# A change to a kernel

A Trainium2 kernel in raw Bass. Each change is traced through the code before it is run; then its result is given, and at the end why.

## The inputs

From the reference program:

~~~python
D_MODEL = 2048
BATCH = 1
SEQ = 256
DEPTH = 1
CONV_CH = 1024
CONV_K = 31
N_HEADS = 8
QK_NOPE = 128
QK_ROPE = 64
V_HEAD = 128
QK_HEAD = QK_NOPE + QK_ROPE
Q_LORA = 768
KV_LORA = 512
ATTN_CH = N_HEADS * V_HEAD
MIX_WIDTH = CONV_CH + ATTN_CH
IN_COLS = 2 * CONV_CH + Q_LORA + KV_LORA + QK_ROPE
ROPE_THETA = 10000.0
Q_BLOCK = 128
D_FF = ((8 * D_MODEL // 3 + 255) // 256) * 256
EPS = 1e-6
POOL_WIDTH = D_MODEL // 2
POOL_WINDOWS = (2, 4, 8, 16)
POOL_GROUP = POOL_WIDTH // len(POOL_WINDOWS)
LRU_WIDTH = D_MODEL // 2
LRU_HEADS = 8
LRU_HEAD_DIM = LRU_WIDTH // LRU_HEADS
CONV_WIDTH = 4
LRU_C = 8.0
MIX_WIDTH_2 = POOL_WIDTH + LRU_WIDTH
IN_PROJ_WIDTH = POOL_WIDTH + 2 * LRU_WIDTH
PEER_HEADS = 8
PEER_N_KEYS = 128
PEER_N_EXPERTS = PEER_N_KEYS * PEER_N_KEYS
PEER_D_KEY = 256
PEER_HALF = PEER_D_KEY // 2
PEER_TOPK = 16
PEER_CHUNK = 128
_drawn_inputs = setup_inputs
def setup_inputs(seed=0):
    out = dict(first_inputs(seed))
    for name, value in second_inputs(seed + 1).items():
        if name != "x":
            out[name + "_2"] = value
    return out
def setup_inputs(seed=0):
    import zlib
    import numpy as np
    out = dict(_drawn_inputs(seed))
    spreads = {}
    factors = {'conv_ln_b': 3.154,
     'norm1_g_2': 3.928,
     'pool_b_2': 7.617,
     'pool_scale_2': 18.987,
     'conv_b_2': 12.506,
     'gate_a_b_2': 64.0,
     'gate_x_b_2': 50.406,
     'norm2_g_2': 30.272,
     'norm_f_g_2': 7.851}
    for name, (base, spread) in spreads.items():
        noise = np.random.default_rng([zlib.crc32(name.encode()), seed]).standard_normal(out[name].shape)
        drawn = base * np.exp(spread * noise) if base else spread * noise
        out[name] = __import__('jax').numpy.asarray(drawn.astype(out[name].dtype))
    for name, factor in factors.items():
        out[name] = (out[name] * factor).astype(out[name].dtype)
    return out
~~~

## The kernel

This version passes the check below. Parts that the changes do not touch are left out, as marked.

~~~python
from contextlib import ExitStack
import numpy as np
import concourse.bass as bass
from concourse import mybir
ALU = mybir.AluOpType
ACT = mybir.ActivationFunctionType
AX = mybir.AxisListType
F32 = mybir.dt.float32
F32R = mybir.dt.float32r
I32 = mybir.dt.int32
U32 = mybir.dt.uint32
P = 128
S = 256
TT = S // P
D = 2048
DT = D // P
CONV_CH = 1024
CT = CONV_CH // P
CONV_K = 31
HEADS = 8
NOPE, ROPE, VH = 128, 64, 128
QK = NOPE + ROPE
QLT = 768 // P
KVT = 512 // P
# ... lines 25 to 28 left out
SCALE = float(QK) ** -0.5
MASKED = -1e30
POOL_WINDOWS = (2, 4, 8, 16)
WMAX = max(POOL_WINDOWS)
# ... lines 33 to 36 left out
TOPK = 16
# ... lines 38 to 40 left out
HROWS = PH * TOPK
# ... lines 42 to 57 left out
ROW_AT = {what: j for j, what in enumerate(ROW_ORDER)}
# ... lines 59 to 61 left out
    before, uses, count, plan = {}, {}, {}, []
# ... lines 63 to 72 left out
        before[b] = (user, count[user])
    return plan
ROW_PLAN = row_buffers()
RING = 4
UNIT = 2048
KU = 8
CG = 256
# ... lines 80 to 86 stand in the diff
            ("keys", 2, False), ("out2", 16, True)]
    unit, piece, plain, free, loads = {}, {}, {}, [], []
    n_piece = n_plain = 0
    for name, n, split in seq:
        unit[name], piece[name], plain[name] = len(free), n_piece, n_plain
        for _ in range(n):
# ... lines 93 to 95 left out
                free.append((True, n_piece))
            else:
                n_plain += 1
# ... lines 99 to 105 stand in the diff
ADDED = ("post", "postf", "n2")
LATE = ("ffn", "n1", "n2")
SPLITS = {"in1": 0, "out1": 4, "ffn": 8, "in2": 16, "out2": 24}
# ... lines 109 to 116 left out
def param_columns():
    at, col = {}, 0
# ... lines 119 to 123 left out
def build(nc, A, out):
    PC, NPARAM = param_columns()
    n_param_dmas = sum(len(t) for t in PARAM_TILES)
    with ExitStack() as ctx:
        def sem(name):
            return ctx.enter_context(nc.semaphore(name))
        base = -(-nc.sbuf_base // 64) * 64
        place = {}
        at = base
# ... lines 133 to 136 left out
        def sb(name, region, start, shape, dt=F32):
            return nc.alloc_sbuf_tensor_at(name, shape, dt, offset=place[region] + 4 * start)
        raw = sb("raw", "raw", 0, [P, RING, UNIT])
        whi = sb("whi", "whi", 0, [P, 4, KU, P], F32R)
        wlo = sb("wlo", "wlo", 0, [P, 4, KU, P], F32R)
        x_split = sb("x_split", "xhi", 0, [P, DT, 2, S], F32R)
        xhi, xlo = x_split[:, :, 0, :], x_split[:, :, 1, :]
        res = sb("res", "res", 0, [P, DT, S])
        tmp = sb("tmp", "tmp", 0, [P, DT, S])
        mix = sb("mix", "mix", 0, [P, DT, S])
# ... lines 147 to 154 left out
        ident = keep("ident", [P, P])
        ones = keep("ones", [P, P])
        rotT = keep("rotT", [P, P])
# ... lines 158 to 161 left out
        rstd = keep("rstd", [P, S])
        small = keep("small", [P, 64])
        x_stat = keep("x_stat", [P, 6])
        halfpi = keep("halfpi", [P, 1])
# ... lines 166 to 177 left out
        conv_a = sb("conv_a", "arena", 0, [P, CT, S])
        conv_u = sb("conv_u", "arena", 2048, [P, CT, CPAD + S])
        q_lat = sb("q_lat", "arena", 4336, [P, QLT, S])
# ... lines 181 to 193 stand in the diff
        hhi, hlo = h_split[:, :, 0, :], h_split[:, :, 1, :]
        silu = sb("silu", "arena", 2 * HCH * S, [P, 2, S])
        hid = sb("hid", "arena", 2 * HCH * S + 2 * S, [P, 2, S])
        LPAD = LCONV - 1
# ... lines 198 to 222 left out
        sc = [sb(f"sc{t}", "xhi", t * 2 * PH * NKEY, [P, PH, 2, NKEY]) for t in range(TT)]
# ... lines 224 to 233 left out
        pl_all = ctx.enter_context(nc.psum_tensor("pl", [P, 2048], F32))
        pg_all = ctx.enter_context(nc.psum_tensor("pg", [P, 2048], F32))
        pl = [pl_all[:, n * 512:(n + 1) * 512] for n in range(4)]
        pg = [pg_all[:, n * 512:(n + 1) * 512] for n in range(4)]
# ... lines 238 to 244 left out
        pos_in = sem("pos_in")
        slot_full = [sem(f"slot_full{n}") for n in range(RING)]
# ... lines 247 to 251 left out
        plain_used = sem("plain_used")
        x_hi = sem("x_hi")
        x_lo = sem("x_lo")
        const_ready = sem("const_ready")
        par_T = sem("par_T")
        par_ready = sem("par_ready")
# ... lines 258 to 267 left out
        norm_sum = sem("norm_sum")
        norm_inv = sem("norm_inv")
        norm_rstd = sem("norm_rstd")
        norm_out = sem("norm_out")
        in1_ready = sem("in1_ready")
        u_ready = sem("u_ready")
        conv_step = sem("conv_step")
        mean_sum = sem("mean_sum")
        centred = sem("centred")
        conv_silu = sem("conv_silu")
        q_ready = sem("q_ready")
        kv_ready = sem("kv_ready")
        freq_done = sem("freq_done")
        trig_arg = sem("trig_arg")
        trig_ready = sem("trig_ready")
# ... lines 283 to 288 stand in the diff
        exp_ready = sem("exp_ready")
        prob_ready = sem("prob_ready")
        pT_done = sem("pT_done")
        pT_ready = sem("pT_ready")
        o_done = sem("o_done")
        o_ready = sem("o_ready")
# ... lines 295 to 367 left out
        def landed(unit):
            return 16 * LOADS[unit]
        def sq_count(n, t4):
            return sum(8 if m in WIDE else -(-k // 4) for m, k in NORMS[:n]) + t4 + 1
        def tiles_before(n):
            return sum(k for m, k in NORMS[:n] if m not in LATE)
        def two_tiles(a, g, i=None):
            return a[:, 2 * g:2 * g + 2, :] if i is None else a[:, bass.ds(i * 4 + 2 * g, 2), :]
        def col(name, t=0, n=1):
            return par[:, PC[name] + t:PC[name] + t + n]
        def conv_tap(k, c):
            return col("conv_w_lo", k * CT + c) if k < 16 else col("conv_w_hi", (k - 16) * CT + c)
        def plain(unit, *shape):
            n = int(np.prod(shape))
            v = raw[:, unit % RING, 0:n]
# ... lines 383 to 389 stand in the diff
            return UNIT0[name] + 2 * (g - first)
        block = ctx.enter_context(nc.Block())
        @block.sync
        def _(sp):
            for t in range(TT):
                sp.dma_start(xin[:, t, :], A["x"][0, t * P:(t + 1) * P, :]).then_inc(x_in[t], 16)
            def slot_free(unit, i=None, step=0):
                if unit < RING:
                    return
                split, count = FREE[unit - RING]
                s = w_lo if split else plain_used
                if i is None:
                    sp.wait_ge(s, count)
                else:
                    sp.wait_ge(s, i * step + (count - step))
            def split_unit(unit, src, k=KU):
                dst = raw[:, unit % RING, 0:k * CG].rearrange("p (k c) -> p k c", k=k)
                sp.dma_start(dst, src).then_inc(slot_full[unit % RING], 16)
            def block_of(w, k0, k, cols, c=CG):
                return w[0, k0 * P:(k0 + k) * P, cols:cols + c].rearrange("(k p) c -> p k c", p=P)
# ... lines 410 to 426 left out
            for t, tile in enumerate(PARAM_TILES):
                r = 0
                for name, rows in tile:
                    if name == "conv_w_lo":
                        src = A["conv_w"][0, 0:16, :]
                    elif name == "conv_w_hi":
                        src = A["conv_w"][0, 16:CONV_K, :]
                    else:
                        src = A[name][0]
                        if len(src.shape) == 1:
                            src = src.rearrange("(a n) -> a n", a=1)
                    flat = src.rearrange("a n -> (a n)").rearrange("(r c) -> r c", c=P)
                    sp.dma_start(prow[r:r + rows, t, :], flat).then_inc(par_in, 16)
# ... lines 440 to 442 left out
            sp.dma_start(angle[:].bitcast(I32), A["positions"].broadcast_to([P, S])).then_inc(pos_in, 16)
            for n in range(2, len(IN1_COLS)):
                group(UNIT0["in1"] + 2 * n, A["w_in"], IN1_COLS[n])
            u = UNIT0["kraw"]
            slot_free(u)
            c = 2 * CONV_CH + (QLT + KVT) * P
# ... lines 449 to 454 stand in the diff
                w = plain(u, QLT // 2, 2 * QK)
                for a in range(2):
# ... lines 457 to 467 stand in the diff
                groups(UNIT0[f"down{j}"], 4, [(A["w_down"], a * CG, 2 * CG, t0, n // 2) for a in range(2)])
            for m in range(4):
                u = UNIT0["in2a"] + m
                slot_free(u)
# ... lines 472 to 474 left out
            for n, w in enumerate(("gate_a_w_2", "gate_x_w_2")):
                u = UNIT0["gates"] + n
                slot_free(u)
                sp.dma_start(plain(u, 8, P), A[w][0].rearrange("h p c -> p h c")).then_inc(slot_full[u % RING], 16)
            for n in range(8, 12):
                if n == 11:
                    u = UNIT0["pool"]
                    slot_free(u)
                    sp.dma_start(plain(u, 4, 2, 2 * P), A["pool_w_2"][0].rearrange("g (k p) c -> p g k c", p=P))\
                        .then_inc(slot_full[u % RING], 16)
                group(in2_unit(n), A["w_in_2"], IN2_COLS[n])
            for n, w in enumerate(("peer_keys1_2", "peer_keys2_2")):
                u = UNIT0["keys"] + n
                slot_free(u)
                sp.dma_start(plain(u, PH, P), A[w][0].rearrange("h p c -> p h c")).then_inc(slot_full[u % RING], 16)
            groups(UNIT0["out2"], 4, [(A["w_out_2"], j * CG, 2 * CG, 0, KU) for j in range(2)])
            sp.wait_ge(lru_y, 8)
            sp.dma_start(gain_d[:], A["norm2_g_2"].broadcast_to([P, D])).then_inc(zgain_in, 16)
# ... lines 493 to 512 left out
            def link(ins):
                steps[0] += 1
                ins.then_inc(const_step, 1)
                pool.wait_ge(const_step, steps[0])
# ... lines 517 to 579 left out
        def _(pe):
# ... lines 581 to 605 left out
            def norm_total(n, sq):
                tiles = NORMS[n][1]
                if n:
                    pe.wait_ge(norm_inv, n)
                for t in range(tiles):
                    if t % 4 == 0:
                        pe.wait_ge(norm_sq, sq_count(n, t // 4))
                    last = mm(pnorm, ones[:], sq[:, t, :], start=(t == 0), stop=(t == tiles - 1))
                last.then_inc(norm_sum, 1)
# ... lines 615 to 659 left out
            def two_groups(piece, arriving, name, apart=True):
# ... lines 661 to 677 left out
                for q in range(4):
                    n = piece + q
                    pe.wait_ge(w_lo, n + 1)
                    for x in range(KU):
                        last = mm(pl[q][:, 0:S], wlo[:, n % 4, x, :], x_split[:, x, 0, :], start=False, stop=False,
                                  skip_group_check=True)
# ... lines 684 to 693 left out
            pe.wait_ge(par_ready, 1)
            pe.wait_ge(xn_ready, 8)
            for j in range(2):
                pe.wait_ge(in1_ready, j + 1)
                group(PIECE0["in1"] + 4 * j, PAIRS[j], arriving="in1", apart=False)
# ... lines 699 to 704 stand in the diff
            pe.wait_ge(slot_full[u % RING], landed(u))
            pe.wait_ge(in1_ready, 14)
            for t in range(DT):
# ... lines 708 to 741 stand in the diff
                for a in range(2):
                    for t in range(KVT):
                        mm(pl[n][:, a * S:(a + 1) * S], w[:, t, a, 0:NOPE], kv_lat[:, t, :], start=(t == 0), stop=(t == KVT - 1))
                if n == 2:
                    pe.wait_ge(kv_ready, 4)
                for tt in range(TT):
                    for t in range(KVT):
# ... lines 749 to 793 stand in the diff
            wide_total("post")
            pairs = 0
            for c, (t0, n) in enumerate(CHUNKS):
# ... lines 797 to 956 left out
        def _(act):
            activation = nc.scalar.activation
            def copy(o, i):
                return nc.scalar.activation(o, i, ACT.Copy)
            def four(bank):
                return bank[:].rearrange("p (a b) -> p a b", a=4)
            def two(bank):
                return bank[:].rearrange("p (a b) -> p a b", a=2)
            def norm_squares(n, src, sq):
                tiles = NORMS[n][1]
                for t in range(0, tiles, 4):
                    e = min(t + 4, tiles)
                    activation(sq[:, t:e, :], src[:, t:e, :], ACT.Square).then_inc(norm_sq, 1)
            def norm_root(n):
                act.wait_ge(norm_inv, n + 1)
                if n:
                    act.wait_ge(norm_out, tiles_before(n))
                activation(rstd[:], invms[:], ACT.Sqrt).then_inc(norm_rstd, 1)
            def weights_hi(unit, piece, k=KU, i=None, step=0, halves=(0, 1), after=None, parts=(0, 1)):
                for half in halves:
                    u = unit + half
                    act.wait_ge(slot_full[u % RING], landed(u) if i is None else i * (2 * step) + landed(u))
                    w = raw[:, u % RING, 0:k * CG].rearrange("p (k f c) -> p k f c", k=k, f=2)
                    for f in parts:
                        n = piece + 2 * half + f
                        if after:
                            act.wait_ge(hi_used, after)
                        elif n >= 4:
                            act.wait_ge(piece_used, n - 3 if i is None else i * step + (n - 3))
                        copy(whi[:, n % 4, 0:k, :], w[:, :, f, :]).then_inc(w_hi, 1)
# ... lines 987 to 1001 left out
            for t in range(TT):
                act.wait_ge(x_in[t], 16)
                activation(xsq[:, t, :], xin[:, t, :], ACT.Square, accum_out=x_stat[:, t:t + 1]).then_inc(x_sq, 1)
                for f4 in range(4):
                    n = 4 * t + f4
                    act.wait_ge(x_T, n + 1)
                    copy(res[:, f4 * 4:f4 * 4 + 4, t * P:(t + 1) * P], four(pg[n % 3])).then_inc(res_ready, 1)
# ... lines 1009 to 1012 left out
            copy(par[:], pl[0][:, 0:NPARAM]).then_inc(par_ready, 1)
            weights_hi(UNIT0["in1"], PIECE0["in1"], halves=(0,))
            for t in range(0, DT, 4):
                act.wait_ge(xn_ready, 4 + t // 4 + 1)
                copy(xhi[:, t:t + 4, :], mix[:, t:t + 4, :]).then_inc(x_hi, 1)
            weights_hi(UNIT0["in1"], PIECE0["in1"], halves=(1,))
            def in1_out(g):
                act.wait_ge(piece_used, PIECE0["in1"] + 4 * (g + 1))
                a, b = PAIRS[g % 2]
                if g < 8:
                    j = g // 2
                    if g % 2 == 0:
                        dst, fn = conv_a[:, 2 * j:2 * j + 2, :], ACT.Copy
                    else:
                        dst, fn = sig[:, j % 2], ACT.Sigmoid
                        if j >= 2:
# ... lines 1029 to 1035 stand in the diff
            for g in range(1, len(IN1_COLS)):
                weights_hi(UNIT0["in1"] + 2 * g, PIECE0["in1"] + 4 * g)
                in1_out(g - 1)
# ... lines 1039 to 1079 stand in the diff
            def exponentials(hd):
                b = hd % 2 * 512
                act.wait_ge(s_max, hd + 1)
                if hd >= 2:
                    act.wait_ge(pT_done, hd - 1)
                m = 40 + hd % 2 * 4
                activation(prob[:, b:b + P], score[:, b:b + P], ACT.Exp, bias=small[:, m:m + 1],
# ... lines 1087 to 1117 stand in the diff
                copy(xhi[:, t:t + 4, :], mix[:, t:t + 4, :]).then_inc(x_hi, 1)
            def gains(a, name, norm, g, i=None):
                done = sq_count(NI[norm], g)
                act.wait_ge(norm_sq, done if i is None else i * 2 + done)
                for f in range(2):
                    t = 2 * g + f
                    if i is None:
                        d, gain = a[:, t, :], col(name, t)
                    else:
                        d = a[:, bass.ds(i * 4 + t, 1), :].rearrange("p a b -> p (a b)")
                        gain = par[:, bass.ds(i * 4 + (PC[name] + t), 1)]
                    last = activation(d, d, ACT.Copy, scale=gain)
                last.then_inc(gained, 1)
            def layer(name, turns, copied, ready, src, sq, next_weights):
                u, n = UNIT0[name], PIECE0[name]
                def out(g, i=None):
                    done = n + 6 if g == 0 and i is None else n + 4 * (g + 1)
                    act.wait_ge(piece_used, done if i is None else i * 8 + done)
                    copy(two_tiles(src, g, i), parts(g % 2)[0]).then_inc(copied, 1)
                    act.wait_ge(ready, 3 + g if i is None else i * 2 + (3 + g))
                    activation(two_tiles(sq, g, i), two_tiles(src, g, i), ACT.Square).then_inc(norm_sq, 1)
# ... lines 1139 to 1342 left out
        def _(dve):
            V = nc.vector
            steps = [0]
            def link(ins):
                steps[0] += 1
                ins.then_inc(dve_step, 1)
                dve.wait_ge(dve_step, steps[0])
            def norm_inverse(n, d):
                dve.wait_ge(norm_sum, n + 1)
                link(V.tensor_scalar(meansq[:], pnorm, 1.0 / d, EPS, ALU.mult, ALU.add))
                if n:
                    dve.wait_ge(norm_rstd, n)
                V.reciprocal(invms[:], meansq[:]).then_inc(norm_inv, 1)
# ... lines 1356 to 1358 left out
            def norm_finish(n, src, gain, dst, d):
                norm_scale(n, d)
                for t in range(NORMS[n][1]):
                    V.scalar_tensor_tensor(dst[:, t, :], src[:, t, :], col(gain, t), rstd[:], ALU.mult, ALU.mult)\
                        .then_inc(norm_out, 1)
            def weights_lo(unit, piece, k=KU, i=None, step=0, between=None, halves=(0, 1), early=False, parts=(0, 1)):
                for half in halves:
                    u = unit + half
                    w = raw[:, u % RING, 0:k * CG].rearrange("p (k f c) -> p k f c", k=k, f=2)
                    for f in parts:
                        n = piece + 2 * half + f
                        dve.wait_ge(w_hi, n + 1 if i is None else i * step + (n + 1))
                        if early:
                            dve.wait_ge(piece_used, n - 3)
                        V.tensor_tensor(wlo[:, n % 4, 0:k, :], w[:, :, f, :], whi[:, n % 4, 0:k, :].bitcast(F32), ALU.subtract)\
                            .then_inc(w_lo, 1)
                        if between:
                            between()
# ... lines 1377 to 1398 left out
            dve.wait_ge(par_ready, 1)
            dve.wait_ge(x_T, 8)
            dve.wait_ge(x_norm, TT)
            for n in range(8):
                t, f4 = n // 4, n % 4
                dve.wait_ge(xn_T, n + 1)
                V.tensor_tensor(mix[:, f4 * 4:f4 * 4 + 4, t * P:(t + 1) * P], pl[1 + n % 3][:].rearrange("p (a b) -> p a b", a=4),
                                col("pre_mix_norm", f4 * 4, 4).unsqueeze(2).broadcast_to([P, 4, P]), ALU.mult).then_inc(xn_ready, 1)
# ... lines 1407 to 1410 left out
            taps = []
            n_taps = [0]
            def add_taps(n):
                for k, c in taps[n_taps[0]:n_taps[0] + n]:
                    u = conv_u[:, c, k:k + S]
                    if k == 0:
                        ins = V.tensor_scalar(conv_a[:, c, :], u, conv_tap(0, c), col("conv_b", c), ALU.mult, ALU.add)
                    else:
                        dve.wait_ge(conv_step, n_taps[0] - 1)
# ... lines 1420 to 1427 stand in the diff
                    V.tensor_tensor(conv_u[:, 2 * j:2 * j + 2, CPAD:], conv_a[:, 2 * j:2 * j + 2, :], sig[:, j % 2], ALU.mult)\
# ... lines 1429 to 1469 stand in the diff
                m = 40 + hd % 2 * 4
# ... lines 1471 to 1479 stand in the diff
            def normalise(hd):
                b = hd % 2 * 512
                m = 42 + hd % 2 * 4
                r = 52 + hd % 2 * 2
                dve.wait_ge(exp_ready, 2 * hd + 2)
                link(V.reciprocal(small[:, r:r + 2], small[:, m:m + 2]))
# ... lines 1486 to 1510 stand in the diff
            def layer(name, turns, copied, ready, dst):
                u, n = UNIT0[name], PIECE0[name]
                def out(g, i=None):
# ... lines 1514 to 1527 left out
            def residual(n, ready, next_gain, name, unit, piece, turn):
                dve.wait_ge(gained, 8 * turn)
                norm_scale(n, D)
                for k in range(9):
                    if k < 8:
                        f = slice(2 * k, 2 * k + 2)
                        V.tensor_tensor(tmp[:, f, :], tmp[:, f, :], rstd[:].unsqueeze(1).broadcast_to([P, 2, S]), ALU.mult)\
                            .then_inc(norm_out, 2)
# ... lines 1536 to 1912 left out
~~~

## The check

Each version is built for the chip and then run in the instruction-level simulator with its race detector on. The run must end, and the outputs must be finite and agree with the reference within bounds. A version can fail by a data race, a semaphore race, a deadlock, NaN or inf, wrong values, a read of memory that it has not written, or a refusal by the build. The simulator fills memory that was never written with NaN and refuses most reads of bytes that still belong to an earlier tile. The race detector takes semaphore waits and drains, with what follows from them, as order. Queue order serves between TensorE's matmuls and transposes, except in the row-tile case below; on another engine it does not order a compute instruction's write after an earlier compute instruction's read, whatever the distance. It also counts as data races, when nothing orders them, two engines on one PSUM bank and 32-partition quadrant, reads included; two matmuls from different row tiles of one tiling mode into one bank and quadrant; and two Pool instructions in which different Q7 cores both read or both write the same 16 partitions, the cores being counted from each operand's start partition. A wait on an engine's compute instruction covers its earlier compute instructions. Most reads of SBUF or PSUM bytes last written under another tensor's name are refused, padding included.

## Change 1, to the kernel above

~~~diff
--- before.py
+++ after.py
@@ -80,7 +80,7 @@
 HCH = 16
 CHUNKS = [(c, min(HCH, FT - c)) for c in range(0, FT, HCH)]
 def unit_plan():
-    seq = [("in1", 26, True), ("kraw", 1, False), ("uq", HEADS, False), ("ukv", HEADS // 2, False), ("out1", 16, True)]
+    seq = [("in1", 26, True), ("kraw", 1, False), ("ukv", HEADS // 2, False), ("uq", HEADS, False), ("out1", 16, True)]
     for j, (_, n) in enumerate(CHUNKS):
         seq += [(f"gu{j}", 2 * n, True), (f"down{j}", 16, True)]
     seq += [("in2a", 16, True), ("gates", 2, False), ("in2b", 6, True), ("pool", 1, False), ("in2c", 2, True),
@@ -99,7 +99,7 @@
                 free.append((False, n_plain))
     return unit, piece, plain, free, loads
 UNIT0, PIECE0, PLAIN0, FREE, LOADS = unit_plan()
-NORMS = (("q", QLT), ("kv", KVT), ("ln", CT), ("conv", CT), ("attn", 8), ("post", 16),
+NORMS = (("kv", KVT), ("q", QLT), ("ln", CT), ("conv", CT), ("attn", 8), ("post", 16),
          ("ffn", 16), ("postf", 16), ("n1", 16), ("n2", 16))
 NI = {name: n for n, (name, _) in enumerate(NORMS)}
 WIDE = ("post", "ffn", "postf", "n1", "n2")
@@ -181,13 +181,15 @@
         kv_lat = sb("kv_lat", "arena", 5872, [P, KVT, S])
         k_raw = sb("k_raw", "arena", 6896, [P, S])
         sig = sb("sig", "arena", 7152, [P, 2, 2, S])
+        sq_ln = sb("sq_ln", "arena", 2048, [P, CT, S])
+        rot = sb("rot", "arena", 7152, [P, HEADS // 2, S])
         mean_b = sb("mean_b", "arena", 8176, [P, S])
         angle = sb("angle", "arena", 8432, [P, S])
         cosT = sb("cosT", "arena", 8688, [P, S])
         sinT = sb("sinT", "arena", 8944, [P, S])
         k_pe = sb("k_pe", "arena", 9200, [P, S])
-        q_nope = sb("q_nope", "xhi", 0, [P, HEADS, S])
-        q_pe = sb("q_pe", "xhi", 2048, [P, HEADS // 2, S])
+        q_nope = sb("q_nope", "wlo", 2048, [P, HEADS, S])
+        q_pe = sb("q_pe", "whi", 3072, [P, HEADS // 2, S])
         k_nope = sb("k_nope", "xlo", 0, [P, HEADS, S])
         v_tok = sb("v_tok", "xlo", 2048, [P, TT, HEADS * VH])
         h_split = sb("h_split", "arena", 0, [P, HCH, 2, S], F32R)
@@ -283,6 +285,8 @@
         rot_done = sem("rot_done")
         rot_read = sem("rot_read")
         roped = sem("roped")
+        rot_step = sem("rot_step")
+        qpe_done = sem("qpe_done")
         s_done = sem("s_done")
         s_ready = sem("s_ready")
         s_max = sem("s_max")
@@ -383,7 +387,7 @@
             if len(shape) == 2:
                 return v.rearrange("p (a b) -> p a b", a=shape[0])
             return v.rearrange("p (a b c) -> p a b c", a=shape[0], b=shape[1])
-        IN1_COLS = [c for j in range(4) for c in (j * CG, CONV_CH + j * CG)] + [2 * CONV_CH + j * CG for j in range(5)]
+        IN1_COLS = [c for j in range(4) for c in (j * CG, CONV_CH + j * CG)] + [2 * CONV_CH + j * CG for j in (3, 4, 0, 1, 2)]
         IN2_COLS = [CONV_CH + j * CG for j in range(4)] + [j * CG for j in range(4)] + [2 * CONV_CH + j * CG for j in range(4)]
         def in2_unit(g):
             name, first = ("in2a", 0) if g < 8 else ("in2b", 8) if g < 11 else ("in2c", 11)
@@ -449,6 +453,11 @@
             for a in range(2):
                 sp.dma_start(plain(u, DT, 2, ROPE)[:, :, a, :], block_of(A["w_in"], 0, DT, c, ROPE))\
                     .then_inc(slot_full[u % RING], 16)
+            for n in range(HEADS // 2):
+                u = UNIT0["ukv"] + n
+                c = 2 * (NOPE + VH)
+                slot_free(u)
+                sp.dma_start(plain(u, KVT, c), block_of(A["w_ukv"], 0, KVT, n * c, c)).then_inc(slot_full[u % RING], 16)
             for m in range(HEADS):
                 u, n, half = UNIT0["uq"] + m, m // 2, m % 2
                 slot_free(u)
@@ -457,11 +466,6 @@
                     for at, c, m in ((a * NOPE, 0, NOPE), (2 * NOPE + a * ROPE, NOPE, ROPE)):
                         src = block_of(A["w_uq"], half * QLT // 2, QLT // 2, (2 * n + a) * QK + c, m)
                         sp.dma_start(w[:, :, at:at + m], src).then_inc(slot_full[u % RING], 16)
-            for n in range(HEADS // 2):
-                u = UNIT0["ukv"] + n
-                c = 2 * (NOPE + VH)
-                slot_free(u)
-                sp.dma_start(plain(u, KVT, c), block_of(A["w_ukv"], 0, KVT, n * c, c)).then_inc(slot_full[u % RING], 16)
             groups(UNIT0["out1"], 4, [(A["w_out"], j * CG, 2 * CG, 0, KU) for j in range(2)], True)
             for j, (t0, n) in enumerate(CHUNKS):
                 groups(UNIT0[f"gu{j}"], n // 2, [(A[w], t0 * P, CG, 0, KU) for w in ("w_gate", "w_up")], j == 0)
@@ -699,6 +703,7 @@
             pe.wait_ge(const_ready, 4)
             mm(pg[0][:, 0:1], freq_row[0:1, :], ones[0:1, 0:1], start=True, stop=True).then_inc(freq_done, 1)
             layer(PIECE0["in1"], 6, in1_ready, first=1, apart=False)
+            norm_total(NI["kv"], tmp[:, 6:10, :])
             pe.wait_ge(in1_ready, 13)
             group(PIECE0["in1"] + 48, PAIRS[0], apart=False)
             u = UNIT0["kraw"]
@@ -708,34 +713,7 @@
                 last = mm(pl[2][:, 0:S], plain(u, DT, 2 * ROPE)[:, t, :], mix[:, t, :], start=(t == 0), stop=(t == DT - 1))
             last.then_inc(plain_used, 1)
             norm_total(NI["q"], tmp)
-            norm_total(NI["kv"], tmp[:, 6:10, :])
-            pe.wait_ge(norm_out, tiles_before(NI["q"] + 1))
-            pe.wait_ge(in1_ready, 16)
-            for n in range(HEADS // 2):
-                if n >= 2:
-                    pe.wait_ge(q_ready, 2 * (n - 1))
-                for half in range(2):
-                    u = UNIT0["uq"] + 2 * n + half
-                    pe.wait_ge(slot_full[u % RING], landed(u))
-                    w = plain(u, QLT // 2, 2 * QK)
-                    for t in range(QLT // 2):
-                        k = half * QLT // 2 + t
-                        for a in range(2):
-                            mm(pl[2 * (n % 2) + a][:, 0:S], w[:, t, a * NOPE:(a + 1) * NOPE], q_lat[:, k, :],
-                               start=(k == 0), stop=(k == QLT - 1))
-                        last = mm(pg[n % 2][:, 0:S], w[:, t, 2 * NOPE:], q_lat[:, k, :], start=(k == 0), stop=(k == QLT - 1))
-                    last.then_inc(plain_used, 1)
-            pe.wait_ge(q_ready, HEADS)
-            for n in range(2):
-                mm(pl[n][:], rotT[:], q_pe[:, 2 * n:2 * n + 2, :], start=True, stop=True)
-            mm(pg[0][:, 0:S], rotT[:], k_raw[:], start=True, stop=True).then_inc(rot_done, 1)
-            pe.wait_ge(conv_step, CONV_K * CT)
-            for t in range(CT):
-                last = mm(pg[2][:, 0:S], ones[:], conv_a[:, t, :], start=(t == 0), stop=(t == CT - 1))
-            last.then_inc(mean_sum, 1)
-            pe.wait_ge(norm_out, tiles_before(NI["kv"] + 1))
-            pe.wait_ge(rot_read, 1)
-            for n in range(HEADS // 2):
+            def keys_values(n):
                 u = UNIT0["ukv"] + n
                 pe.wait_ge(slot_full[u % RING], landed(u))
                 w = plain(u, KVT, 2, NOPE + VH)
@@ -749,45 +727,101 @@
                         last = mm(pg[tt][:, n % 2 * S:(n % 2 + 1) * S], kv_lat[:, t, tt * P:(tt + 1) * P],
                                   w[:, t, :, NOPE:NOPE + VH], start=(t == 0), stop=(t == KVT - 1))
                 last.then_inc(plain_used, 1)
-                if n == 1:
-                    norm_total(NI["ln"], tmp[:, 0:8, :])
-            pe.wait_ge(roped, 1)
+            def head_queries(n, half):
+                u = UNIT0["uq"] + 2 * n + half
+                pe.wait_ge(slot_full[u % RING], landed(u))
+                w = plain(u, QLT // 2, 2 * QK)
+                if half == 0 and n >= 2:
+                    pe.wait_ge(q_ready, 2 * (n - 1))
+                if n:
+                    pe.wait_ge(rot_read, n if n < 3 or half == 0 else n + 1)
+                    pe.wait_ge(q_ready, 2 * n - 1)
+                for a in (2, 0, 1):
+                    for t in range(QLT // 2):
+                        k = half * QLT // 2 + t
+                        bank = pg[0][:, 0:S] if a == 2 else pl[n % 2][:, a * S:(a + 1) * S]
+                        last = mm(bank, w[:, t, a * NOPE:(a + 1) * NOPE], q_lat[:, k, :], start=(k == 0 and a != 1), stop=(k == QLT - 1),
+                                  skip_group_check=True)
+                    if half == 1 and a == 2:
+                        last.then_inc(qpe_done, 1)
+                last.then_inc(plain_used, 1)
+            def rotate(n):
+                pe.wait_ge(q_ready, 2 * (n + 1 if n < 2 else n) + 1)
+                pe.wait_ge(rot_read, n + 1)
+                mm(pg[0][:, S:2 * S], rotT[:], q_pe[:, n, :], start=(n != 2), stop=True, skip_group_check=True).then_inc(rot_done, 1)
+            pe.wait_ge(norm_out, tiles_before(NI["kv"] + 1))
+            pe.wait_ge(in1_ready, 15)
+            keys_values(0)
+            pe.wait_ge(in1_ready, 16)
+            mm(pg[2][:, S:2 * S], rotT[:], k_raw[:], start=True, stop=True).then_inc(rot_done, 1)
+            keys_values(1)
+            keys_values(2)
+            keys_values(3)
+            pe.wait_ge(rot_read, 1)
+            pe.wait_ge(conv_step, CONV_K * CT)
+            for t in range(CT):
+                last = mm(pg[2][:, 0:S], ones[:], conv_a[:, t, :], start=(t == 0), stop=(t == CT - 1))
+            last.then_inc(mean_sum, 1)
+            pe.wait_ge(norm_out, tiles_before(NI["q"] + 1))
             pe.wait_ge(kv_ready, 8)
+            head_queries(0, 0)
+            head_queries(0, 1)
+            head_queries(1, 0)
+            head_queries(1, 1)
+            rotate(0)
+            norm_total(NI["ln"], sq_ln)
             def scores(hd):
                 if hd >= 2:
                     pe.wait_ge(s_ready, hd - 1)
+                pe.wait_ge(roped, hd // 2 + 2)
+                pe.wait_ge(q_ready, hd // 2 * 2 + 2)
                 for qt, at, n in ((0, 0, P), (1, P, S)):
                     q = slice(qt * P, (qt + 1) * P)
-                    mm(pl[hd % 2][:, at:at + n], q_nope[:, hd, q], k_nope[:, hd, 0:n], start=True, stop=False)
+                    mm(pl[2 + hd % 2][:, at:at + n], q_nope[:, hd, q], k_nope[:, hd, 0:n], start=True, stop=False)
                     r = slice(hd % 2 * ROPE, (hd % 2 + 1) * ROPE)
-                    last = mm(pl[hd % 2][:, at:at + n], q_pe[r, hd // 2, q], k_pe[r, 0:n], start=False, stop=True)
+                    last = mm(pl[2 + hd % 2][:, at:at + n], q_pe[r, hd // 2, q], k_pe[r, 0:n], start=False, stop=True)
                 last.then_inc(s_done, 1)
             prob = tmp[:, 8:12, :].rearrange("p a b -> p (a b)")
             probT = tmp[:, 12:16, :].rearrange("p a b -> p (a b)")
-            scores(0)
-            scores(1)
-            for hd in range(HEADS):
+            def transposes(hd):
                 b = hd % 2 * 512
                 pe.wait_ge(prob_ready, hd + 1)
                 if hd >= 2:
-                    pe.wait_ge(pT_ready, hd - 1)
+                    pe.wait_ge(o_ready, hd - 1)
                 for n in range(3):
-                    last = nc.tensor.transpose(pl[2 + hd % 2][:, n * P:(n + 1) * P], prob[:, b + n * P:b + (n + 1) * P], ident[:])
+                    last = nc.tensor.transpose(pg[1 + hd % 2][:, n * P:(n + 1) * P], prob[:, b + n * P:b + (n + 1) * P], ident[:])
                 last.then_inc(pT_done, 1)
-                if hd + 2 < HEADS:
-                    scores(hd + 2)
+            def values(hd):
+                b = hd % 2 * 512
                 pe.wait_ge(pT_ready, hd + 1)
-                if hd >= 2:
-                    pe.wait_ge(o_ready, hd - 1)
                 v = slice(hd * VH, (hd + 1) * VH)
                 mm(pg[1 + hd % 2][:, 0:S], v_tok[:, 0, v], probT[:, b:b + S], start=True, stop=False, skip_group_check=True)
                 mm(pg[1 + hd % 2][:, P:S], v_tok[:, 1, v], probT[:, b + S:b + S + P], start=False, stop=True,
                    skip_group_check=True).then_inc(o_done, 1)
-                if hd == 1:
-                    norm_total(NI["conv"], conv_a)
-            half_group(PIECE0["out1"], 0, PAIRS[0], arriving="out1")
+            def pair(n, between):
+                scores(2 * n)
+                scores(2 * n + 1)
+                between()
+                transposes(2 * n)
+                transposes(2 * n + 1)
+                if n == 2:
+                    rotate(3)
+                values(2 * n)
+                values(2 * n + 1)
+            def between_0():
+                head_queries(2, 0)
+                head_queries(2, 1)
+                rotate(1)
+            def between_1():
+                norm_total(NI["conv"], conv_a)
+                head_queries(3, 0)
+                rotate(2)
+            pair(0, between_0)
+            pair(1, between_1)
+            pair(2, lambda: head_queries(3, 1))
+            pair(3, lambda: half_group(PIECE0["out1"], 0, PAIRS[0], arriving="out1"))
+            half_group(PIECE0["out1"] + 2, 0, PAIRS[1])
             norm_total(NI["attn"], tmp)
-            half_group(PIECE0["out1"] + 2, 0, PAIRS[1])
             half_group(PIECE0["out1"] + 4, 1, PAIRS[0], arriving="out1")
             half_group(PIECE0["out1"] + 6, 1, PAIRS[1])
             layer(PIECE0["out1"], 4, out1_ready, first=1)
@@ -1029,7 +1063,7 @@
                             act.wait_ge(u_ready, j - 1)
                 else:
                     j = g - 8
-                    dst, fn = (q_lat[:, 2 * j:2 * j + 2, :] if j < 3 else kv_lat[:, 2 * j - 6:2 * j - 4, :]), ACT.Copy
+                    dst, fn = (kv_lat[:, 2 * j:2 * j + 2, :] if j < 2 else q_lat[:, 2 * j - 4:2 * j - 2, :]), ACT.Copy
                 activation(dst[:, 0, :], a[:, 0:S], fn)
                 activation(dst[:, 1, :], b[:, 0:S], fn).then_inc(in1_ready, 1)
             PAIRS = (pl[0:2], pl[2:4])
@@ -1039,41 +1073,37 @@
                 if g == 2:
                     act.wait_ge(freq_done, 1)
                     copy(small[:, 32:33], pg[0][:, 0:1]).then_inc(par_ready, 1)
+                if g == 10:
+                    act.wait_ge(in1_ready, 12)
+                    norm_squares(NI["kv"], kv_lat, tmp[:, 6:10, :])
+                if g == 11:
+                    act.wait_ge(const_ready, 7)
+                    act.wait_ge(trig_arg, 2)
+                    activation(sinT[:], sinT[:], ACT.Sin).then_inc(trig_ready, 1)
+                    activation(cosT[:], cosT[:], ACT.Sin, bias=halfpi[:], scale=-1.0).then_inc(trig_ready, 1)
+            norm_root(NI["kv"])
             in1_out(len(IN1_COLS) - 1)
             act.wait_ge(in1_ready, 15)
             norm_squares(NI["q"], q_lat, tmp)
-            norm_squares(NI["kv"], kv_lat, tmp[:, 6:10, :])
             act.wait_ge(plain_used, PLAIN0["kraw"] + 1)
             copy(k_raw[:], pl[2][:, 0:S]).then_inc(in1_ready, 1)
             norm_root(NI["q"])
-            norm_root(NI["kv"])
-            act.wait_ge(const_ready, 7)
-            act.wait_ge(trig_arg, 2)
-            activation(sinT[:], sinT[:], ACT.Sin).then_inc(trig_ready, 1)
-            activation(cosT[:], cosT[:], ACT.Sin, bias=halfpi[:], scale=-1.0).then_inc(trig_ready, 1)
             for n in range(HEADS // 2):
-                act.wait_ge(plain_used, PLAIN0["uq"] + 2 * n + 2)
-                for a in range(2):
-                    last = copy(q_nope[:, 2 * n + a, :], pl[2 * (n % 2) + a][:, 0:S])
-                last.then_inc(q_ready, 1)
-                copy(q_pe[:, n, :], pg[n % 2][:, 0:S]).then_inc(q_ready, 1)
-            act.wait_ge(centred, CT)
-            act.wait_ge(norm_sum, NI["kv"] + 1)
-            norm_squares(NI["ln"], conv_a, tmp)
-            for n in range(HEADS // 2):
-                if n == 2:
-                    norm_root(NI["ln"])
-                elif n == 3:
-                    act.wait_ge(norm_out, tiles_before(NI["ln"] + 1))
-                    for c in range(CT):
-                        activation(mix[:, c, :], conv_a[:, c, :], ACT.Silu, bias=col("conv_ln_b", c)).then_inc(conv_silu, 1)
-                    act.wait_ge(conv_silu, CT)
-                    norm_squares(NI["conv"], mix, conv_a)
                 act.wait_ge(plain_used, PLAIN0["ukv"] + n + 1)
                 copy(k_nope[:, 2 * n:2 * n + 2, :], two(pl[n])).then_inc(kv_ready, 1)
                 if n % 2:
                     for a in range(2):
                         copy(v_tok[:, a, n // 2 * 512:(n // 2 + 1) * 512], pg[a][:]).then_inc(kv_ready, 1)
+            def queries_out(n):
+                act.wait_ge(qpe_done, n + 1)
+                copy(q_pe[:, n, :], pg[0][:, 0:S]).then_inc(q_ready, 1)
+                act.wait_ge(plain_used, PLAIN0["uq"] + 2 * n + 2)
+                copy(q_nope[:, 2 * n:2 * n + 2, :], two(pl[n % 2])).then_inc(q_ready, 1)
+            queries_out(0)
+            act.wait_ge(centred, CT)
+            norm_squares(NI["ln"], conv_a, sq_ln)
+            queries_out(1)
+            norm_root(NI["ln"])
             score = tmp[:, 0:4, :].rearrange("p a b -> p (a b)")
             prob = tmp[:, 8:12, :].rearrange("p a b -> p (a b)")
             probT = tmp[:, 12:16, :].rearrange("p a b -> p (a b)")
@@ -1087,31 +1117,42 @@
                            accum_out=small[:, m + 2:m + 3]).then_inc(exp_ready, 1)
                 activation(prob[:, b + P:b + 3 * P], score[:, b + P:b + 3 * P], ACT.Exp, bias=small[:, m + 1:m + 2],
                            accum_out=small[:, m + 3:m + 4]).then_inc(exp_ready, 1)
+            def prob_out(hd):
+                act.wait_ge(pT_done, hd + 1)
+                if hd >= 2:
+                    act.wait_ge(o_done, hd - 1)
+                copy(probT[:, hd % 2 * 512:hd % 2 * 512 + 3 * P], pg[1 + hd % 2][:, 0:3 * P]).then_inc(pT_ready, 1)
             def outputs(hd):
                 act.wait_ge(o_done, hd + 1)
                 copy(mix[:, 8 + hd, :], pg[1 + hd % 2][:, 0:S]).then_inc(o_ready, 1)
-            exponentials(0)
-            for hd in range(HEADS):
-                if hd + 1 < HEADS:
-                    exponentials(hd + 1)
-                act.wait_ge(pT_done, hd + 1)
-                if hd >= 2:
-                    act.wait_ge(o_done, hd - 1)
-                copy(probT[:, hd % 2 * 512:hd % 2 * 512 + 3 * P], pl[2 + hd % 2][:, 0:3 * P]).then_inc(pT_ready, 1)
-                if hd:
-                    outputs(hd - 1)
-                if hd == 1:
+            for n in range(HEADS // 2):
+                exponentials(2 * n)
+                exponentials(2 * n + 1)
+                if n == 0:
+                    act.wait_ge(norm_out, tiles_before(NI["ln"] + 1))
+                    for c in range(CT):
+                        activation(mix[:, c, :], conv_a[:, c, :], ACT.Silu, bias=col("conv_ln_b", c)).then_inc(conv_silu, 1)
+                    queries_out(2)
+                elif n == 1:
                     norm_root(NI["conv"])
-                if hd == HEADS - 2:
+                elif n == 2:
+                    queries_out(3)
+                elif n == 3:
+                    act.wait_ge(norm_out, tiles_before(NI["conv"] + 1))
+                    for t in range(0, 8, 4):
+                        copy(xhi[:, t:t + 4, :], mix[:, t:t + 4, :]).then_inc(x_hi, 1)
+                prob_out(2 * n)
+                prob_out(2 * n + 1)
+                outputs(2 * n)
+                if n == 0:
+                    act.wait_ge(conv_silu, CT)
+                    norm_squares(NI["conv"], mix, conv_a)
+                outputs(2 * n + 1)
+                if n == 2:
                     weights_hi(UNIT0["out1"], PIECE0["out1"], halves=(0,))
-            act.wait_ge(s_max, HEADS)
-            act.wait_ge(norm_out, tiles_before(NI["conv"] + 1))
-            for t in range(0, 8, 4):
-                copy(xhi[:, t:t + 4, :], mix[:, t:t + 4, :]).then_inc(x_hi, 1)
-            outputs(HEADS - 1)
+            weights_hi(UNIT0["out1"], PIECE0["out1"], halves=(1,))
             act.wait_ge(o_ready, HEADS)
             norm_squares(NI["attn"], mix[:, 8:16, :], tmp)
-            weights_hi(UNIT0["out1"], PIECE0["out1"], halves=(1,))
             norm_root(NI["attn"])
             for t in range(8, DT, 4):
                 act.wait_ge(norm_out, tiles_before(NI["attn"]) + t - 4)
@@ -1420,8 +1461,22 @@
                         ins = V.scalar_tensor_tensor(conv_a[:, c, :], u, conv_tap(k, c), conv_a[:, c, :], ALU.mult, ALU.add)
                     ins.then_inc(conv_step, 1)
                     n_taps[0] += 1
+            def trig():
+                dve.wait_ge(pos_in, 16)
+                dve.wait_ge(par_ready, 2)
+                link(V.tensor_copy(c_, a_.bitcast(I32)))
+                link(V.tensor_scalar(a_, c_, small[:, 32:33], None, ALU.mult))
+                link(V.tensor_scalar(s_, a_, 1.0 / TURN, None, ALU.mult))
+                link(V.tensor_scalar(s_, s_, MAGIC, None, ALU.add))
+                link(V.tensor_scalar(s_, s_, MAGIC, None, ALU.subtract))
+                for part in (T1, T2, T3):
+                    link(V.scalar_tensor_tensor(a_, s_, -part, a_, ALU.mult, ALU.add))
+                V.tensor_scalar(s_, a_, 3.1415925, -3.1415925, ALU.min, ALU.max).then_inc(trig_arg, 1)
+                V.scalar_tensor_tensor(c_, a_, -1.0, a_, ALU.mult, ALU.max).then_inc(trig_arg, 1)
             for g in range(1, len(IN1_COLS)):
-                weights_lo(UNIT0["in1"] + 2 * g, PIECE0["in1"] + 4 * g, between=lambda: add_taps(4))
+                weights_lo(UNIT0["in1"] + 2 * g, PIECE0["in1"] + 4 * g, between=lambda: add_taps(4 if g < 9 else 3))
+                if g == 9:
+                    trig()
                 if g % 2 == 0 and g <= 8:
                     j = g // 2 - 1
                     dve.wait_ge(in1_ready, 2 + g)
@@ -1429,41 +1484,30 @@
                         .then_inc(u_ready, 1)
                     dve.wait_ge(u_ready, j + 1)
                     taps += [(k, c) for k in range(CONV_K) for c in (2 * j, 2 * j + 1)]
-            dve.wait_ge(pos_in, 16)
-            dve.wait_ge(par_ready, 2)
-            link(V.tensor_copy(c_, a_.bitcast(I32)))
-            link(V.tensor_scalar(a_, c_, small[:, 32:33], None, ALU.mult))
-            link(V.tensor_scalar(s_, a_, 1.0 / TURN, None, ALU.mult))
-            link(V.tensor_scalar(s_, s_, MAGIC, None, ALU.add))
-            link(V.tensor_scalar(s_, s_, MAGIC, None, ALU.subtract))
-            for part in (T1, T2, T3):
-                link(V.scalar_tensor_tensor(a_, s_, -part, a_, ALU.mult, ALU.add))
-            V.tensor_scalar(s_, a_, 3.1415925, -3.1415925, ALU.min, ALU.max).then_inc(trig_arg, 1)
-            V.scalar_tensor_tensor(c_, a_, -1.0, a_, ALU.mult, ALU.max).then_inc(trig_arg, 1)
+            norm_finish(NI["kv"], kv_lat, "kv_norm", kv_lat, KVT * P)
+            add_taps(24)
             norm_finish(NI["q"], q_lat, "q_norm", q_lat, QLT * P)
-            norm_finish(NI["kv"], kv_lat, "kv_norm", kv_lat, KVT * P)
-            add_taps(len(taps))
             dve.wait_ge(trig_ready, 2)
             dve.wait_ge(rot_done, 1)
-            rot = tmp[:, 8:8 + HEADS // 2, :]
-            for n in range(2):
-                V.tensor_tensor(rot[:, 2 * n:2 * n + 2, :], pl[n][:].rearrange("p (a b) -> p a b", a=2),
-                                s_.unsqueeze(1).broadcast_to([P, 2, S]), ALU.mult)
-            V.tensor_tensor(k_pe[:], pg[0][:, 0:S], s_, ALU.mult).then_inc(rot_read, 1)
+            V.tensor_tensor(k_pe[:], pg[2][:, S:2 * S], s_, ALU.mult).then_inc(rot_read, 1)
+            V.tensor_tensor(k_raw[:], k_raw[:], c_, ALU.mult).then_inc(rot_step, 1)
+            dve.wait_ge(rot_read, 1)
+            dve.wait_ge(rot_step, 1)
+            V.tensor_tensor(k_pe[:], k_pe[:], k_raw[:], ALU.add).then_inc(roped, 1)
+            add_taps(len(taps))
             dve.wait_ge(mean_sum, 1)
             link(V.tensor_scalar(mean_b[:], pg[2][:, 0:S], 1.0 / CONV_CH, None, ALU.mult))
             for c in range(CT):
                 V.tensor_tensor(conv_a[:, c, :], conv_a[:, c, :], mean_b[:], ALU.subtract).then_inc(centred, 1)
-            dve.wait_ge(rot_read, 1)
-            V.tensor_tensor(q_pe[:], q_pe[:], c_.unsqueeze(1).broadcast_to([P, HEADS // 2, S]), ALU.mult)
-            link(V.tensor_tensor(k_raw[:], k_raw[:], c_, ALU.mult))
-            V.tensor_tensor(q_pe[:], q_pe[:], rot, ALU.add)
-            V.tensor_tensor(k_pe[:], k_pe[:], k_raw[:], ALU.add).then_inc(roped, 1)
-            dve.wait_ge(centred, CT)
-            norm_finish(NI["ln"], conv_a, "conv_ln_g", conv_a, CONV_CH)
+            def rope(n):
+                dve.wait_ge(rot_done, n + 2)
+                V.tensor_tensor(rot[:, n, :], pg[0][:, S:2 * S], s_, ALU.mult).then_inc(rot_read, 1)
+                V.tensor_tensor(q_pe[:, n, :], q_pe[:, n, :], c_, ALU.mult).then_inc(rot_step, 1)
+                dve.wait_ge(rot_read, n + 2)
+                dve.wait_ge(rot_step, n + 2)
+                V.tensor_tensor(q_pe[:, n, :], q_pe[:, n, :], rot[:, n, :], ALU.add).then_inc(roped, 1)
             score = tmp[:, 0:4, :].rearrange("p a b -> p (a b)")
             prob = tmp[:, 8:12, :].rearrange("p a b -> p (a b)")
-            dve.wait_ge(roped, 1)
             dve.wait_ge(const_ready, 7)
             def head_scores(hd):
                 b = hd % 2 * 512
@@ -1471,9 +1515,11 @@
                 dve.wait_ge(s_done, hd + 1)
                 if hd >= 2:
                     dve.wait_ge(exp_ready, 2 * (hd - 1))
-                V.scalar_tensor_tensor(score[:, b:b + 3 * P], pl[hd % 2][:, 0:3 * P], SCALE,
+                V.scalar_tensor_tensor(score[:, b:b + 3 * P], pl[2 + hd % 2][:, 0:3 * P], SCALE,
                                        mask[:].rearrange("p a b -> p (a b)"), ALU.mult, ALU.add).then_inc(s_ready, 1)
                 dve.wait_ge(s_ready, hd + 1)
+                if hd:
+                    dve.wait_ge(s_max, hd)
                 V.tensor_reduce(small[:, 48:49], score[:, b:b + P], AX.X, ALU.max)
                 link(V.tensor_reduce(small[:, 49:50], score[:, b + P:b + 3 * P], AX.X, ALU.max))
                 V.tensor_scalar(small[:, m:m + 2], small[:, 48:50], -1.0, None, ALU.mult).then_inc(s_max, 1)
@@ -1486,25 +1532,38 @@
                 link(V.tensor_scalar(prob[:, b:b + P], prob[:, b:b + P], small[:, r:r + 1], None, ALU.mult))
                 V.tensor_scalar(prob[:, b + P:b + 3 * P], prob[:, b + P:b + 3 * P], small[:, r + 1:r + 2], None, ALU.mult)\
                     .then_inc(prob_ready, 1)
+            def finish(n, src, gain):
+                dve.wait_ge(norm_rstd, n + 1)
+                for t in range(CT):
+                    V.scalar_tensor_tensor(src[:, t, :], src[:, t, :], col(gain, t), rstd[:], ALU.mult, ALU.mult).then_inc(norm_out, 1)
+            rope(0)
+            dve.wait_ge(centred, CT)
+            norm_inverse(NI["ln"], CONV_CH)
             head_scores(0)
-            dve.wait_ge(s_max, 1)
             head_scores(1)
+            finish(NI["ln"], conv_a, "conv_ln_g")
+            rope(1)
             normalise(0)
-            for hd in range(HEADS):
-                if hd + 1 < HEADS:
-                    normalise(hd + 1)
-                if hd + 2 < HEADS:
-                    dve.wait_ge(s_max, hd + 2)
-                    head_scores(hd + 2)
-                if hd == 1:
-                    norm_inverse(NI["conv"], CONV_CH)
-                elif 2 <= hd < 6:
-                    dve.wait_ge(norm_rstd, NI["conv"] + 1)
-                    for t in range(2 * hd - 4, 2 * hd - 2):
-                        V.scalar_tensor_tensor(mix[:, t, :], mix[:, t, :], col("conv_out_norm", t), rstd[:], ALU.mult, ALU.mult)\
-                            .then_inc(norm_out, 1)
+            normalise(1)
+            head_scores(2)
+            head_scores(3)
+            norm_inverse(NI["conv"], CONV_CH)
+            normalise(2)
+            normalise(3)
+            rope(2)
+            dve.wait_ge(conv_silu, CT)
+            finish(NI["conv"], mix, "conv_out_norm")
+            head_scores(4)
+            head_scores(5)
+            normalise(4)
+            normalise(5)
+            rope(3)
             weights_lo(UNIT0["out1"], PIECE0["out1"], halves=(0,))
+            head_scores(6)
+            head_scores(7)
             input_lo("out1", mix, (0, 4))
+            normalise(6)
+            normalise(7)
             weights_lo(UNIT0["out1"], PIECE0["out1"], halves=(1,))
             norm_finish(NI["attn"], mix[:, 8:16, :], "attn_out_norm", mix[:, 8:16, :], HEADS * VH)
             input_lo("out1", mix, (8, 12))
~~~

### Trace

1. Inventory, in diff order.
- `seq`: ukv before uq. Units become in1 0..25, kraw 26, ukv 27..30, uq 31..38, out1 39 on.
- `NORMS`: kv is norm 0, q is norm 1.
- `sq_ln` at arena 2048, `rot` at 7152, `q_nope` at wlo 2048, `q_pe` at whi 3072.
- New semaphores `rot_step`, `qpe_done`; `IN1_COLS` tail reordered to (3, 4, 0, 1, 2).
- SP: ukv loads moved before uq.
- PE: kv norm early, then `keys_values`, `head_queries`, `rotate`, `pair`; scores move to pl[2..3], transposes to pg[1..2].
- ACT: kv squares at g==10, Sin at g==11, `queries_out`, `prob_out`, new attention loop.
- DVE: `trig` at g==9, kv finish first, per-pair `rope`, `finish`, unrolled heads.

2. Placement. `sq_ln` is 8*256=2048 words, inside conv_u (2048..4336). ACT writes it after `act.wait_ge(centred, CT)`, which follows every DVE tap. `rot` is 1024 words, 7152..8176, exactly sig's bytes, ending at mean_b; sig's last reader was waited by `dve.wait_ge(u_ready, j + 1)`. Each `rot[:, n, :]` is written whole before its read.

3. q_nope and q_pe. A whi/wlo piece is 8*128=1024 words. q_nope fills wlo pieces 2 and 3; q_pe fills whi piece 3, ending at 4096. Could in1 pieces 50, 51 still be in use? `act.wait_ge(qpe_done, n + 1)` and the plain_used wait follow group 12 on PE. Out1 starts at piece 52: half 0 takes slots 0, 1, so there is no overlap. Half 1 takes slots 2, 3. On ACT it follows exponentials(7), which waits s_max 8; on DVE it follows head_scores(7), which waits s_done 8. PE's last q_nope and q_pe reads are therefore finished.

4. Column order. Offsets 3*256=768 and 1024 are kv; j<2 goes to kv_lat, and j=2..4 give q_lat[0:2], [2:4], [4:6]. in1_ready after in1_out(g) is 3+g, so 12 at g==10 means groups 8 and 9 are stored. The kv squares increment norm_sq to 1, q's two make 3, ln's two make 5; `sq_count` agrees.

5. Early norms: is there a cycle? PE's kv total needs ACT at g==10, which needs only piece_used 40. ACT at g==11 needs trig_arg from DVE after weights_lo(9). `norm_root(NI["kv"])` needs norm_inv 1 from DVE after weights_lo(12), whose w_hi 52 is already issued. norm_out is 4 after kv and 10 after q, matching `tiles_before`. The loop ends.

6. Loads. plain_used: kraw 1, ukv 2..5, uq 6..13; PE consumes in that order. Unit 31 needs 27 freed, unit 39 needs 35, unit 40 needs 36. The body computing LOADS is partly left out; it runs over names in `seq`.

7. keys_values. (0) writes pl[0] after in1_ready 15. Rotating k into pg[2] and keys_values(1) come after 16, so ACT's read of pl[2] is over before keys_values(2). kv_ready reaches 4 after n=1 and 8 after n=3; the v banks are reused only after 4. The mean into pg[2][:, 0:S] waits rot_read 1, so DVE's k read of that bank is over.

8. head_queries bits. Order a = 2, 0, 1. In pl[n%2], a=0 starts at k=0 and clears the whole bank; a=1 never starts and overwrites on clear bits, as the Trainium skill states for two groups in one bank and quadrant. Half 1 accumulates.

9. Does a rotate break an open sum in pg[0]? Only head_queries(3,0) is split from (3,1) by rotate(2), which uses `start=(n != 2)`, so False. The start at (3,0) cleared columns S:2S, hence rotate(2) overwrites and the q sum's bits survive.

10. pg[0] sharing, ACT against DVE against PE. q_ready runs q_pe0=1, q_nope0=2, q_pe1=3, and on to 8. rotate(0) waits 3, so ACT's second q_pe read precedes DVE's rope(0). head_queries(2) waits rot_read 2, before ACT's third read. rotate(1) waits 5. head_queries(3,0) waits rot_read 3; (3,1) waits 4, so rope(2) has read. rotate(3) waits 7. No two engines meet on this bank.

11. Rope counts. rot_done n+2, rot_read n+2, rot_step n+2, with the key's share being 1; roped n+2 equals the scores wait `hd // 2 + 2`. The add waits both preceding products. q_pe's rewrite follows rot_done, so PE's read is done.

12. Attention pg[1], pg[2]. transposes(0) follows kv_ready 8; transposes(1) follows prob_ready 2, after DVE's mean read was waited by link. values(hd) waits pT_ready hd+1 and overwrites after ACT read. transposes(2) waits o_ready 1. probT reuse: prob_out(2) waits o_done 1. In score/small, head_scores(hd) waits s_max hd before rewriting small[48:50], and exp_ready 2*(hd-1) before score and the m columns.

13. Cycles, pair 0: PE rotate(1) needs q_ready 5, from ACT after silu, from DVE `finish` ln after head_scores(1), from scores(1), already issued. DVE rope(1) then runs, then normalise(0). Pair 1: DVE norm_inverse(conv) needs PE's total, which needs ACT's squares at n=0. Pair 2: rope(3) needs rotate(3), after transposes(5), after normalise(5), which precedes it. Pair 3: half_group needs input_lo, placed before normalise(6); its xhi copies precede prob_out(6). All close.

14. Is xhi free in pair 3? x_split tiles 0..7 fill the 4096 words before k_nope, where q_nope stood formerly; nothing lives there now. Tiles 8..15 cover k_nope and v_tok and are copied after o_ready 8.

15. Out1 banks. half_group in pair 3 uses PAIRS[0]; if that is pl[0:2], as on ACT, scores(6) waited q_ready 8, so ACT has read pl[1]. The second call, into pl[2:4], follows values(7), whose chain through prob_ready 8 lies after head_scores(7). half_group's body, pnorm's bank and input_lo are left out. Piece order on ACT, DVE and PE agrees with the moved attn total: half 1 weights precede the attn squares or finish on both.

16. tmp: score over q squares follows norm_sum 2. Attn squares into tmp[0:8] follow s_max 8, after DVE's reads of score.

17. Weighing: no fault was found. The riskiest access is the shared pg[0] with q's split sum; `start=(n != 2)` and `rot_read, n if n < 3 or half == 0 else n + 1` close it. The forecast is a pass, with left-out helpers as the residual risk.

Verdict before the run: it passes the check (chance of passing: 82 in 100).

### Result

The version passed the check. It also gave the right result on a Trainium2 chip.

## Why change 1 passed

A near version failed with a data race:

~~~text
PsumBankConflict: PSUM bank conflict (core 0): PE WRITE(pg) and the earlier DVE READ(pg) both use PSUM bank 6, partitions 0-31, and nothing orders them: the earlier instruction is DVE instruction #348 and engine PE is only synchronized with DVE instructions through #347.
Prior Instruction I-11605 : DVE TensorTensor wait:S[rot_done]>=1 out=[dt.float32@k_pe_90_set:[[256, 128], [1, 256]]] in=[dt.float32@pg_set+1280:[[2048, 128], [1, 256]], dt.float32@sinT_89_set:[[256, 128], [1, 256]]] op=AluOpType.mult  update:S[rot_read]++1
[cut]
~~~

From that version to this one (the hunks that bear on the fault; 6 others are left out):

~~~diff
--- before.py
+++ after.py
@@ -754,4 +758,5 @@
             keys_values(2)
             keys_values(3)
+            pe.wait_ge(rot_read, 1)
             pe.wait_ge(conv_step, CONV_K * CT)
             for t in range(CT):
@@ -1484,5 +1488,4 @@
             add_taps(24)
             norm_finish(NI["q"], q_lat, "q_norm", q_lat, QLT * P)
-            add_taps(len(taps))
             dve.wait_ge(trig_ready, 2)
             dve.wait_ge(rot_done, 1)
@@ -1492,4 +1495,5 @@
             dve.wait_ge(rot_step, 1)
             V.tensor_tensor(k_pe[:], k_pe[:], k_raw[:], ALU.add).then_inc(roped, 1)
+            add_taps(len(taps))
             dve.wait_ge(mean_sum, 1)
             link(V.tensor_scalar(mean_b[:], pg[2][:, 0:S], 1.0 / CONV_CH, None, ALU.mult))
~~~

The easiest place to break is `pg[2]`, bank 6. `rotT` applied to `k_raw` writes `pg[2][:, S:2 * S]`, DVE reads it into `k_pe`, and PE then sums the mean into `pg[2][:, 0:S]`. The columns are disjoint, but the check and the Trainium skill's PSUM page both forbid two engines on one bank and quadrant at the same time.

In the near version PE waited only for `conv_step` at `CONV_K * CT` = 248, and DVE ran `add_taps(len(taps))` before the key product. The wait therefore covered the taps and not the read after them. That fits the message: read at `pg_set+1280` (2*512+256), DVE #348, with PE synchronized through #347. The PE instruction is unnamed; the mean matmul is very likely it.

Here `pe.wait_ge(rot_read, 1)` stands before the mean, and that read increments `rot_read`. The taps also moved behind the key product: 96+48+24 = 168 are issued earlier, so 80 remain. Count 248 now comes after the read and covers it too, because a wait on an engine's compute instruction covers its earlier compute instructions. Either change alone should order the pair; neither was run alone. The new wait closes no cycle: from PE, DVE's key product needs nothing later than `rot_done` 1, which PE issued before `keys_values(1)`, and its `trig_ready` 2 comes from ACT's Sin at `g == 11`.

The trace in hindsight. The forecast was right. Step 7 decided it: "The mean into pg[2][:, 0:S] waits rot_read 1, so DVE's k read of that bank is over" names the pair and line behind the near version's fault. It leaves out that the moved taps make `conv_step` a second cover. Step 17 ranks `pg[0]` as the riskiest, while the near run broke on `pg[2]`. Steps 6 and 15 rest partly on left-out lines (the LOADS code, `half_group`, the bank of `pnorm`, `input_lo`), and step 14 on left-out region places; the pass settles those doubts for the check, and the right result on the chip agrees with it.

To carry over. When a consumer's PSUM read is moved on its engine, or gets a bank that another matmul fills in other columns, check that waits or drains, with what follows from them, order the next TensorE write to that bank after the read, for instance by a wait on the read itself or on a later compute instruction of that engine. A count reached by earlier instructions does not cover the read.
